# A change to a kernel

A Trainium2 kernel in raw Bass. Each change is traced through the code before it is run; then its result is given, and at the end why.

## The inputs

From the reference program:

~~~python
D_MODEL = 1024
BATCH = 1
SEQ = 512
DEPTH = 2
MEM_LEN = 256
EPS = 1e-6
ROPE_THETA = 500000.0
Q_BLOCK = 128
DIFF_HEADS = 8
DIFF_HEAD_DIM = 64
DIFF_V_DIM = 2 * DIFF_HEAD_DIM
DIFF_ROT_DIM = DIFF_HEAD_DIM // 4
DIFF_QK_WIDTH = DIFF_HEADS * 2 * DIFF_HEAD_DIM
DIFF_V_WIDTH = DIFF_HEADS * DIFF_V_DIM
DIFF_LAMBDA_STD = 0.1
MLA_HEADS = 8
MLA_Q_LORA = 512
MLA_KV_LORA = 256
MLA_NOPE_DIM = 64
MLA_ROPE_DIM = 32
MLA_V_DIM = 64
MLA_QK_DIM = MLA_NOPE_DIM + MLA_ROPE_DIM
MLA_V_WIDTH = MLA_HEADS * MLA_V_DIM
CROSS_HEADS = 4
CROSS_HEAD_DIM = 128
CROSS_WIDTH = CROSS_HEADS * CROSS_HEAD_DIM
N_BRANCHES = 3
FFN_HIDDEN = -(-8 * D_MODEL // (3 * 256)) * 256
IN_SIZES = (DIFF_QK_WIDTH, DIFF_QK_WIDTH, DIFF_V_WIDTH, MLA_Q_LORA, MLA_KV_LORA, MLA_ROPE_DIM, CROSS_WIDTH, N_BRANCHES * D_MODEL)
IN_COLS = sum(IN_SIZES)
IN_SPLIT_POINTS = tuple(sum(IN_SIZES[:j + 1]) for j in range(len(IN_SIZES) - 1))
kernel_name = "hybrid_diffattn_mla_memxattn_gated_trunk"
def setup_inputs(seed: int = 0) -> dict:
    key = jax.random.key(seed)
    ks = iter(jax.random.split(key, 32))
    def w(shape):
        return jax.random.normal(next(ks), shape, jnp.float32) * (shape[-2] ** -0.5)
    def gain(shape):
        return 1.0 + 0.02 * jax.random.normal(next(ks), shape, jnp.float32)
    x = jax.random.normal(next(ks), (BATCH, SEQ, D_MODEL), jnp.float32)
    mem = jax.random.normal(next(ks), (BATCH, MEM_LEN, D_MODEL), jnp.float32)
    offsets = jax.random.randint(next(ks), (BATCH, 1), 0, 1024, dtype=jnp.int32)
    positions = offsets + jnp.arange(SEQ, dtype=jnp.int32)[None, :]
    return {
        "x": x,
        "mem": mem,
        "positions": positions,
        "attn_norm_w": gain((DEPTH, D_MODEL)),
        "w_in": w((DEPTH, D_MODEL, IN_COLS)),
        "diff_lambda": DIFF_LAMBDA_STD * jax.random.normal(next(ks), (DEPTH, 4, DIFF_HEAD_DIM), jnp.float32),
        "diff_subln_w": gain((DEPTH, DIFF_V_DIM)),
        "w_o_diff": w((DEPTH, DIFF_V_WIDTH, D_MODEL)),
        "mla_q_norm_w": gain((DEPTH, MLA_Q_LORA)),
        "mla_w_uq": w((DEPTH, MLA_Q_LORA, MLA_HEADS * MLA_QK_DIM)),
        "mla_kv_norm_w": gain((DEPTH, MLA_KV_LORA)),
        "mla_w_ukv": w((DEPTH, MLA_KV_LORA, MLA_HEADS * (MLA_NOPE_DIM + MLA_V_DIM))),
        "w_o_mla": w((DEPTH, MLA_V_WIDTH, D_MODEL)),
        "mem_norm_w": gain((DEPTH, D_MODEL)),
        "w_mem_kv": w((DEPTH, D_MODEL, 2 * CROSS_WIDTH)),
        "w_o_cross": w((DEPTH, CROSS_WIDTH, D_MODEL)),
        "w_out": w((DEPTH, D_MODEL, D_MODEL)),
        "ffn_norm_w": gain((DEPTH, D_MODEL)),
        "w_gate_up": w((DEPTH, D_MODEL, 2 * FFN_HIDDEN)),
        "w_down": w((DEPTH, FFN_HIDDEN, D_MODEL)),
        "final_norm_w": gain((D_MODEL,)),
    }
def setup_inputs(seed=0):
    import zlib
    import numpy as np
    out = dict(_drawn_inputs(seed))
    spreads = {}
    factors = {'attn_norm_w': 2.793,
     'diff_subln_w': 4.478,
     'mla_q_norm_w': 8.0,
     'mla_kv_norm_w': 8.0,
     'mem_norm_w': 8.0,
     'ffn_norm_w': 2.901,
     'final_norm_w': 2.949}
    for name, (base, spread) in spreads.items():
        noise = np.random.default_rng([zlib.crc32(name.encode()), seed]).standard_normal(out[name].shape)
        drawn = base * np.exp(spread * noise) if base else spread * noise
        out[name] = __import__('jax').numpy.asarray(drawn.astype(out[name].dtype))
    for name, factor in factors.items():
        out[name] = (out[name] * factor).astype(out[name].dtype)
    return out
~~~

## The kernel

This version passes the check below. Parts that the changes do not touch are left out, as marked.

~~~python
import math
from contextlib import ExitStack
import numpy as np
import concourse.bass as bass
from concourse import mybir
F32 = mybir.dt.float32
F32R = mybir.dt.float32r
BF16 = mybir.dt.bfloat16
I32 = mybir.dt.int32
ACT = mybir.ActivationFunctionType
ALU = mybir.AluOpType
AX = mybir.AxisListType
P = 128
D = 1024
SEQ = 512
MEM = 256
DEPTH = 2
# ... lines 18 to 20 left out
NT = SEQ // P
NM = MEM // P
HEADS = 8
CROSS = 4
ROT_D, ROT_M = 16, 32
Q_LORA, KV_LORA = 512, 256
# ... lines 27 to 46 left out
CAUSAL = NT * (NT + 1) // 2 * P
G_ATTN, G_FFN, G_MEM, G_Q, G_KV, G_SUB, G_LAM, G_N = 0, 8, 16, 24, 28, 30, 31, 32
GAIN_COLS = DEPTH * G_N + KD
def q_off(t):
    return P * t * (t + 1) // 2
def k_off(j):
    return P * (NT * j - j * (j - 1) // 2)
class Tally:
    def __init__(self, sem, by, before=1, **stages):
        self.sem, self.by, self.start, total = sem, by, {}, 0
        for name, (per, steps) in stages.items():
            self.start[name] = (total, per)
            total += per * steps
        self.total, self.before = total, before
    def at(self, layer, stage, step=0, k=0):
        base, per = self.start[stage]
        return layer * self.total + step * per + (self.before + base + k)
    def index(self, layer, stage, step=0, k=0):
        base, per = self.start[stage]
        return layer * self.total + step * per + (base + k)
    def end(self, layers):
        return self.before + layers * self.total
def build_trunk(nc, x, mem, x_rows, positions, w_in, w_ckv, diff_lambda, w_o_diff, mla_w_uq, mla_w_ukv, w_o_mla, w_mem_kv,
                w_o_cross, w_out, w_gate_up, w_down, gain_cols, out, table_scratch, x_scratch, gate_scratch, rstd_scratch, v_scratch, c_scratch, q_latent, r_latent, k_latent):
    ctx = ExitStack()
    with ctx:
        def sem(name):
            return ctx.enter_context(nc.semaphore(name))
# ... lines 75 to 116 left out
        stat = {k: [here(f"{n}_{k}", [P, NT]) for n in ("top", "bias", "total", "inv")]
# ... lines 118 to 126 left out
        def at(name, offset, shape, dt=F32):
            return nc.alloc_sbuf_tensor_at(name, shape, dt, offset=base + offset)
# ... lines 129 to 143 left out
        T = 56 * KB
        p_a = at("p_a", T, [P, CAUSAL])
# ... lines 146 to 239 left out
        exp_done = Tally(sem("exp_done"), "act", C=(4, CROSS), B=(12, HEADS))
        prob_ready = Tally(sem("prob_ready"), "ve", C=(1, CROSS), B=(2, HEADS))
# ... lines 242 to 267 left out
        gate_stored = [Tally(sem(f"gate_stored{b}"), "act", A=(16, 1), Z=((0, 16)[b], 1), B=(16, HEADS - 1), L=((48, 32)[b], 1)) for b in range(2)]
        gate_n_stored = Tally(sem("gate_n_stored"), "act", N=(32, 1))
        gate_loaded = [Tally(sem(f"gate_loaded{b}"), "act", E=(96, 2)) for b in range(2)]
        gate_scaled = Tally(sem("gate_scaled"), "ve", E=(12, 2))
        mla_ready = Tally(sem("mla_ready"), "ve", Z=(3, 1))
        diff_ready = Tally(sem("diff_ready"), "ve", B=(2, HEADS))
        qk_hi = Tally(sem("qk_hi"), "act", B=(6, HEADS))
        qk_split = Tally(sem("qk_split"), "ve", B=(2, HEADS))
        x_stored = Tally(sem("x_stored"), "act", N1=(64, 1))
        x_loaded = Tally(sem("x_loaded"), "act", E=(16, 1))
        SSQ = dict(N1=(1, 1), A=(1, 1), B=(1, HEADS), N2=(1, 1))
        ssq_full = Tally(sem("ssq_full"), "pe", **SSQ)
        ssq_read = Tally(sem("ssq_read"), "act", **SSQ)
        rms_ready = Tally(sem("rms_ready"), "act", **SSQ)
        SQ = dict(C=(1, CROSS), F=(4, 2), H=(2, 4))
        sum_high = Tally(sem("sum_high"), "act", A=(1, 1), N2=(1, 1))
        sum_split = Tally(sem("sum_split"), "ve", A=(1, 1), N2=(1, 1))
        tile_ready = Tally(sem("tile_ready"), "ve", **SQ)
        sq_done = Tally(sem("sq_done"), "act", **SQ)
        sq_added = Tally(sem("sq_added"), "ve", 2, **SQ)
        rstd_done = Tally(sem("rstd_done"), "ve", N1=(1, 1))
        rstd_stored = Tally(sem("rstd_stored"), "act", N=(16, 1))
        rstd_loaded = Tally(sem("rstd_loaded"), "act", A=(16, 1))
        kv_done = Tally(sem("kv_done"), "pe", A=(3, 1))
        kv_squared = Tally(sem("kv_squared"), "act", A=(4, 1))
        kv_meaned = Tally(sem("kv_meaned"), "ve", A=(1, 1))
        kv_rooted = Tally(sem("kv_rooted"), "act", A=(2, 1))
        kv_ready = Tally(sem("kv_ready"), "ve", Z=(NT, 1))
        kv_flipped = Tally(sem("kv_flipped"), "pe", Z=(3, 1))
        a_squared = Tally(sem("a_squared"), "act", B=(2, HEADS))
        inv_ready = Tally(sem("inv_ready"), "ve", B=(1, HEADS))
        p_scaled = Tally(sem("p_scaled"), "act", B=(1, HEADS))
        a_added = Tally(sem("a_added"), "ve", B=(1, HEADS))
        a_high = Tally(sem("a_high"), "act", B=(1, HEADS))
        a_split = Tally(sem("a_split"), "ve", B=(1, HEADS))
        NORM = dict(A=(QT + KVT, 1), F=(4, 2), H=(2, 4))
        pair_ready = Tally(sem("pair_ready"), "ve", A=(QT, 1), F=(4, 2), H=(2, 4))
        pair_hi = Tally(sem("pair_hi"), "act", KD + 1, **NORM)
        pair_lo = Tally(sem("pair_lo"), "ve", KD + 1, **NORM)
        gl_ready = Tally(sem("gl_ready"), "ve", N1=(1, 1))
        mem_loaded = Tally(sem("mem_loaded"), "act", H=(32, 1))
        memh_hi = Tally(sem("memh_hi"), "act", N1=(KD, 1))
        memh_lo = Tally(sem("memh_lo"), "ve", N1=(KD, 1))
        outs_split_hi = Tally(sem("outs_split_hi"), "act", E=(16, 1))
        outs_split = Tally(sem("outs_split"), "ve", E=(16, 1))
        sig_ready = Tally(sem("sig_ready"), "act", E=(12, 2))
        od_used = Tally(sem("od_used"), "ve", E=(4, 2))
        om_used = Tally(sem("om_used"), "ve", E=(4, 2))
        oc_used = Tally(sem("oc_used"), "ve", E=(4, 2))
        mix_ready = Tally(sem("mix_ready"), "ve", E=(4, 2))
        mix_split_hi = Tally(sem("mix_split_hi"), "act", E=(4, 2))
        mix_split = Tally(sem("mix_split"), "ve", E=(4, 2))
        HID = dict(G=(2, FT // 2))
        gate_read = Tally(sem("gate_read"), "ve", **HID)
        silu_sig = Tally(sem("silu_sig"), "act", **HID)
        gate_used = Tally(sem("gate_used"), "ve", **HID)
        hid_ready = Tally(sem("hid_ready"), "ve", **HID)
        hid_split_hi = Tally(sem("hid_split_hi"), "act", **HID)
        hid_split = Tally(sem("hid_split"), "ve", **HID)
        const_step, const_ready = sem("const_step"), sem("const_ready")
        in_gain, in_mem, in_pos, in_lam = (sem(n) for n in ("in_gain", "in_mem", "in_pos", "in_lam"))
        in_x_row = [sem(f"in_x_row{t}") for t in range(NT)]
        in_x = [sem(f"in_x{quarter}") for quarter in range(4)]
        pre_act = sem("pre_act")
        pre_chain = sem("pre_chain")
        pre_vec, tables_stored, rope_ready = (sem(n) for n in ("pre_vec", "tables_stored", "rope_ready"))
        x_squared, x_rooted, x_root_ready, mem_squared, mem_added, mem_summed, mem_rooted, mem_sum_full, mem_rstd_done = (
            sem(n) for n in ("x_squared", "x_rooted", "x_root_ready", "mem_squared", "mem_added", "mem_summed", "mem_rooted", "mem_sum_full", "mem_rstd_done"))
# ... lines 336 to 341 stand in the diff
        tallies = [
            sq_done, sq_added, sum_high, sum_split, slot_hi, slot_done, tile_done, uq_copied, uq_split, ur_copied, ur_split, k_nope_copied, k_nope_split, q_stored, k_stored, latent_loaded, mv_high, mv_split, low_copied, om_done, score_full, bias_ready,
            exp_done, prob_ready, flip_full, flip_hi, flip_read, att_full, att_read, kv_copied,
            mla_ready, diff_ready, qk_hi, qk_split, x_stored, x_loaded, mem_loaded, xq_copied, v_copied, v_flipped, v_stored, v_loaded, v_high, v_split, xq_high, xq_split, xk_high, xk_split, c_flipped, c_stored, c_loaded, c_high, c_split, gate_copied, *gate_stored, gate_n_stored,
            *gate_loaded, gate_scaled, ssq_full, ssq_read, rms_ready, tile_ready, rstd_done, rstd_stored, rstd_loaded, kv_done,
            kv_squared, kv_meaned, kv_rooted, kv_ready, kv_flipped, a_squared, inv_ready, p_scaled, a_added, a_high, a_split, pair_ready, pair_hi, pair_lo, gl_ready, memh_hi, memh_lo,
            outs_split_hi, outs_split, sig_ready, od_used, om_used, oc_used, mix_ready,
            mix_split_hi, mix_split, gate_read, silu_sig, gate_used, hid_ready, hid_split_hi, hid_split,
            vec_step,
        ]
        def ring(stage, s, e=0):
            first, per = slot_done.start[stage]
            return (first + e * per + s) % 4
        def of_head(n, k):
            return ("Z", 0, (8, 0, 7)[k]) if n == 0 else ("B", n - 1, (0, 1, 3)[k])
        V, Q, K = range(3)
        def flip_of(h, k):
            return flip[k % 2]
        def half_of(h):
            return slice(64 * (h % 2), 64 * (h % 2) + 64)
        def rope_of(h):
            return slice(ROPE_M * (h % 4), ROPE_M * (h % 4) + ROPE_M)
        def start_counts(engine, by, started=()):
            for t in tallies:
                if t.by == by and t not in started:
                    engine.sem_inc(t.sem, 1)
        block = ctx.enter_context(nc.Block())
        @block.sync
        def _(sp):
            def load_x(quarter):
                k = slice(quarter * 2, (quarter + 1) * 2)
                sp.dma_start(xT[:, k, :], x[:, k, :]).then_inc(in_x[quarter], 16)
            def load_x_row(t):
                sp.dma_start(x_row[:, t, :], x_rows[:, t, :]).then_inc(in_x_row[t], 16)
            load_x(0)
            def slot(l, stage, step, s, *parts):
                sp.wait_ge(slot_lo.sem, slot_lo.at(l, stage, step, s - 1))
                assert len(parts) == 2
                half = ring(stage, s, step if stage == "B" else 0) % 2
                for col, src in parts:
                    sp.dma_start(raw[half][:, col:col + src.shape[1]], src).then_inc(raw_full[half], 16)
            def tiles(w, l, k0, k1, tile, width=P):
                v = w[l:l + 1, bass.ds(tile, 1), :, k0 * width:k1 * width]
                return v.rearrange("a t p c -> (a t p) c")
            def whole(w, l, tile):
                return (0, tiles(w, l, 0, 4, tile)), (4 * P, tiles(w, l, 4, 8, tile))
            def cross_slots(l, i):
                slot(l, "C", i, 0, *whole(w_in, l, i + (T_XQ + 1)))
                slot(l, "C", i, 1, *whole(w_mem_kv, l, i + 1))
                slot(l, "C", i, 2, *whole(w_mem_kv, l, i + (CROSS + 1)))
                slot(l, "C", i, 3, *whole(w_in, l, i + (T_CQ + 1)))
            def two_tiles(l, tile):
                return (0, tiles(mla_w_uq, l, 0, QT, tile)), (QT * P, tiles(mla_w_uq, l, 0, QT, tile + 1))
            def wide(l, half):
                return (0, tiles(mla_w_ukv, l, 0, 1, half, 512)), (512, tiles(mla_w_ukv, l, 1, 2, half, 512))
            def gate(l, i):
                return whole(w_in, l, T_GATE + i)
            def store_values(l, h):
                sp.wait_ge(v_flipped.sem, v_flipped.at(l, "B", h, 1))
                sp.wait_ge(v_loaded.sem, v_loaded.at(l, "B", h))
                sp.dma_start(v_scratch[h % 2, :, :], v_turned[:, :]).then_inc(v_stored.sem, 16)
            def load_values(l, h):
                sp.wait_ge(v_stored.sem, v_stored.at(l, "B", h, 16))
                sp.wait_ge(att_full.sem, att_full.at(l, "B", h - 1))
                blocks = v_scratch[h % 2, :, :].rearrange("(a j) (t b i) -> b j t a i", a=4, t=NT, b=4)
                for b in range(4):
                    rows = v_rows[h % 2][32 * b:32 * b + 32, :, :].rearrange("j t (a i) -> j t a i", a=4)
                    sp.dma_start(rows, blocks[b]).then_inc(v_loaded.sem, 16)
# ... lines 410 to 426 left out
                    sp.wait_ge(score_full.sem, score_full.at(l, "B", h - 1, 3))
# ... lines 428 to 516 left out
        def _(pool):
# ... lines 518 to 545 left out
            total = slot_lo.total * DEPTH
# ... lines 547 to 556 left out
            with pool.Fori(0, total // 4 - 1) as r:
# ... lines 558 to 561 left out
        def _(pe):
# ... lines 563 to 613 left out
                pe.wait_ge(flip_read.sem, flip_read.at(l, stage, step, k - 1) if stage == "B" or k else flip_read.at(l, stage, step, 0))
                return flip_of(step, k) if stage == "B" else flip[k % 2]
            def causal_scores(l, h, n):
                pe.wait_ge(exp_done.sem, exp_done.at(l, "B", h, 4 * n))
# ... lines 618 to 631 left out
            def causal_flip(l, h, n, part):
                p, k0 = (p_a, 0) if n == 0 else (p_b, 3)
                if part == 0:
                    pe.wait_ge(prob_ready.sem, prob_ready.at(l, "B", h, n + 1))
                fills = ((0,), (1,)) if part == 0 else ((2, 3),)
                for f, js in enumerate(fills):
                    k = k0 + 2 * part + f
                    b, col = flip_bank(l, "B", h, k), 0
                    for j in js:
                        for t in range(j, NT):
                            ins = nc.tensor.transpose(b[:, col:col + P], p[:, q_off(t) + j * P:q_off(t) + (j + 1) * P], ident[:, :])
# ... lines 643 to 645 left out
                pe.wait_ge(flip_read.sem, flip_read.at(l, "B", h, 6))
                pe.wait_ge(v_split.sem, v_split.at(l, "B", h, 1))
                pe.wait_ge(att_read.sem, att_read.at(l, "B", h, 1))
# ... lines 649 to 655 left out
                pe.wait_ge(flip_read.sem, flip_read.at(l, "B", h, 3))
                pe.wait_ge(att_read.sem, att_read.at(l, "B", h))
# ... lines 658 to 676 left out
            def latent_keys(l, banks):
                width = KV_LORA + ROPE_M
                pe.wait_ge(exp_done.sem, exp_done.at(l, "B", 0))
                pe.wait_ge(flip_read.sem, flip_read.at(l, "B", 0))
# ... lines 681 to 709 left out
                pe.wait_ge(a_split.sem, a_split.at(l, "B", h, 1))
                mm(proj[1][:, :], ones_r[:, :], sq_hi[:, :], start=True, stop=True).then_inc(ssq_full.sem, 1)
            def latent_scores(l, h):
                pe.wait_ge(latent_loaded.sem, latent_loaded.at(l, "B", h, 48))
# ... lines 714 to 721 left out
                    pe.wait_ge(diff_ready.sem, diff_ready.at(l, "B", h, 2))
                    head_squares(l, h - 1)
                pe.wait_ge(qk_split.sem, qk_split.at(l, "B", h, 2))
# ... lines 725 to 730 left out
                unit(l, "B", h, 2, 0, (v_copied, v_copied.at(l, "B", n, 1)), KD, h_rhs, w=w(2)).then_inc(slot_done.sem, 1)
                latent_attend(l, h)
                unit(l, "B", h, 3, 1, (diff_ready, diff_ready.at(l, "B", n, 1)), KD, h_rhs, w=w(3)).then_inc(slot_done.sem, 1)
# ... lines 734 to 736 left out
                unit(l, "B", h, 4, 0, None, 4, lambda k: h_rhs(k + 4), first=4 * P, start=False, w=w(4)).then_inc(slot_done.sem, 1)
                latent_scores(l, n)
                causal_attend(l, h)
            def last_head(l, h):
# ... lines 741 to 743 left out
                pe.wait_ge(diff_ready.sem, diff_ready.at(l, "B", h, 2))
                head_squares(l, h - 1)
                pe.wait_ge(qk_split.sem, qk_split.at(l, "B", h, 2))
# ... lines 747 to 759 left out
                pe.wait_ge(exp_done.sem, exp_done.at(l, "B", h + 1))
# ... lines 761 to 776 left out
            def cross_scores(l, i):
                pe.wait_ge(kv_copied.sem, kv_copied.at(l, "C", i, 1))
                pe.wait_ge(xq_copied.sem, xq_copied.at(l, "C", i, 1))
                pe.wait_ge(exp_done.sem, exp_done.at(l, "C", i))
# ... lines 781 to 795 left out
            def cross_flip(l, i):
                pe.wait_ge(prob_ready.sem, prob_ready.at(l, "C", i, 1))
                for j in range(NM):
                    b = flip_bank(l, "C", i, j)
                    for t in range(NT):
                        ins = nc.tensor.transpose(b[:, t * P:(t + 1) * P], p_a[:, t * MEM + j * P:t * MEM + (j + 1) * P], ident[:, :])
# ... lines 802 to 920 left out
                query_tiles(l, 3, (proj[1], att), ((diff_ready, diff_ready.at(l, "B", 0, 1)), (mla_ready, mla_ready.at(l, "Z", 0, 2))))
# ... lines 922 to 926 left out
                pe.wait_ge(ssq_read.sem, ssq_read.at(l, "B", 0))
# ... lines 928 to 955 left out
                                pe.wait_ge(ssq_read.sem, ssq_read.at(l, "B", HEADS))
# ... lines 957 to 1041 left out
        def _(act):
            sc = nc.scalar
# ... lines 1044 to 1047 left out
            def copy(out, in_):
                return sc.activation(out, in_, ACT.Copy)
# ... lines 1050 to 1068 left out
            def exps(l, stage, step, n, k, p, scale, first=0, last=NT):
                _, bias, total, _ = stat[k]
                act.wait_ge(bias_ready.sem, bias_ready.at(l, stage, step, n + 1))
                for t in range(first, last):
                    if stage == "C":
                        src, dst = score[t // 2][:, (t % 2) * MEM:(t % 2 + 1) * MEM], p[:, t * MEM:(t + 1) * MEM]
                    else:
                        src = score[{3: 0, 1: 1, 2: 2}[t]][:, 0:(t + 1) * P] if t else first_sum[:, :]
                        dst = p[:, q_off(t):q_off(t) + (t + 1) * P]
                    sc.activation(dst, src, ACT.Exp, bias=bias[:, t:t + 1], scale=scale,
                                  accum_out=total[:, t:t + 1]).then_inc(exp_done.sem, 1)
# ... lines 1080 to 1085 left out
                    act.wait_ge(att_full.sem, att_full.at(l, "B", h, n))
# ... lines 1087 to 1089 left out
                    act.wait_ge(flip_full.sem, flip_full.at(l, "B", h, k + 3))
# ... lines 1091 to 1095 left out
                act.wait_ge(att_full.sem, att_full.at(l, "B", h))
                act.wait_ge(v_loaded.sem, v_loaded.at(l, "B", h, 64))
                copy(v_hi[:, 0:NT - 1, :], v_rows[h % 2][:, 0:NT - 1, :]).then_inc(v_high.sem, 1)
            def query_nope(l, k, s, n, b):
                if n == 0:
                    act.wait_ge(tile_done.sem, tile_done.at(l, "Z", 0, s))
                else:
                    act.wait_ge(slot_done.sem, slot_done.at(l, "Z", 0, s + 1))
                copy(q_parts[k][:, 0, :], b[:, :]).then_inc(uq_copied.sem, 1)
            def key_nope(l, k, b):
                if k < 3:
                    act.wait_ge(tile_done.sem, tile_done.at(l, "Z", 0, k + 4))
                else:
                    act.wait_ge(slot_done.sem, slot_done.at(l, "Z", 0, 6))
                copy(k_parts[k][:, 0, :], b[:, :]).then_inc(k_nope_copied.sem, 1)
            def latent_value_high(l, t, b):
                if t < 3:
                    act.wait_ge(tile_done.sem, tile_done.at(l, "Z", 0, t + 7))
                else:
                    act.wait_ge(slot_done.sem, slot_done.at(l, "Z", 0, 7))
                copy(mv[:, :, t, 0:V_M], b[:, :].rearrange("p (h d) -> p h d", h=HEADS)).then_inc(mv_high.sem, 1)
            def query_turned(l, r):
                act.wait_ge(mla_ready.sem, mla_ready.at(l, "Z", 0, r + 1))
                copy(r_parts[r][:, 0, :], r_whole[r][:, :]).then_inc(ur_copied.sem, 1)
            def squares(l, stage, step, k, src):
                act.wait_ge(tile_ready.sem, tile_ready.at(l, stage, step, k + 1))
                act.wait_ge(sq_added.sem, sq_added.at(l, stage, step, k))
                scale = (Q_LORA if stage == "C" else D) ** -0.5
                sc.activation(square[:, :], src, ACT.Square, scale=scale).then_inc(sq_done.sem, 1)
            def rms(l, stage, step, k, sums=ssq, r=rstd):
                act.wait_ge(ssq_full.sem, ssq_full.at(l, stage, step, k + 1))
                sc.activation(r[:, :], sums[:, :], ACT.Ln, bias=eps[:, 0:1]).then_inc(ssq_read.sem, 1)
                act.wait_ge(ssq_read.sem, ssq_read.at(l, stage, step, k + 1))
                sc.activation(r[:, :], r[:, :], ACT.Exp, scale=-0.5).then_inc(rms_ready.sem, 1)
            def sum_hi_copy(added, dst, src):
                act.wait_ge(sq_added.sem, added)
                copy(dst[:, :], src[:, :]).then_inc(sum_high.sem, 1)
            def pair_high(l, stage, k, dst, step=0):
                act.wait_ge(pair_ready.sem, pair_ready.at(l, stage, step, k + 1))
                copy(dst, pair[:, k % 2, :]).then_inc(pair_hi.sem, 1)
            def query_high(l, h):
                act.wait_ge(diff_ready.sem, diff_ready.at(l, "B", h, 1))
                copy(q1[0:64, :], mid[0:64, :]).then_inc(qk_hi.sem, 1)
                copy(q2[64:P, :], mid[64:P, :]).then_inc(qk_hi.sem, 1)
            def key_high(l, h):
                act.wait_ge(diff_ready.sem, diff_ready.at(l, "B", h, 2))
                copy(k1[0:64, :], mid[0:64, :]).then_inc(qk_hi.sem, 1)
                copy(k2[64:P, :], mid[64:P, :]).then_inc(qk_hi.sem, 1)
                copy(k1[64:P, :], mid[0:64, :]).then_inc(qk_hi.sem, 1)
                copy(k2[0:64, :], mid[64:P, :]).then_inc(qk_hi.sem, 1)
            def outs_high(l, k):
                copy(outs_hi[:, k, :], outs[:, k, :]).then_inc(outs_split_hi.sem, 1)
            def att_mla(l, h):
                act.wait_ge(att_full.sem, att_full.at(l, "B", h, 1))
                copy(att_low[0:V_M, :], att[V_M:2 * V_M, :]).then_inc(low_copied.sem, 1)
            def att_square(l, h):
                act.wait_ge(att_full.sem, att_full.at(l, "B", h, 2))
                act.wait_ge(ssq_full.sem, ssq_full.at(l, "B", h))
                act.wait_ge(att_read.sem, att_read.at(l, "B", h, 1))
                sc.activation(a_sq[0:64, :], att[0:64, :], ACT.Square, scale=float(P) ** -0.5).then_inc(a_squared.sem, 1)
                sc.activation(sq_up[0:64, :], att[64:P, :], ACT.Square, scale=float(P) ** -0.5).then_inc(a_squared.sem, 1)
            def scale_first(l, h):
                act.wait_ge(inv_ready.sem, inv_ready.at(l, "B", h, 1))
                for t in range(NT):
                    s = p_b[:, q_off(t):q_off(t) + (t + 1) * P]
                    ins = sc.activation(s, s, ACT.Copy, scale=stat["d1"][3][:, t:t + 1])
                ins.then_inc(p_scaled.sem, 1)
            def att_sum_high(l, h):
                act.wait_ge(a_added.sem, a_added.at(l, "B", h, 1))
                copy(sq_hi[0:64, :], a_sq[0:64, :]).then_inc(a_high.sem, 1)
# ... lines 1166 to 1171 stand in the diff
                causal_high(l, h, 0, 0)
                act.wait_ge(flip_full.sem, flip_full.at(l, "B", h))
                exps(l, "B", h, 1, "d1", p_b, DIFF_SCALE)
                split_ahead(l, "B", h, 1, h)
                causal_high(l, h, 0, 1)
                scale_first(l, h)
                if h:
                    act.wait_ge(att_read.sem, att_read.at(l, "B", h))
                    outs_high(l, h - 1)
                act.wait_ge(flip_full.sem, flip_full.at(l, "B", h, 3))
                exps(l, "B", h, 2, "d2", p_a, DIFF_SCALE)
                split_ahead(l, "B", h, 2, h)
                query_high(l, n)
                copy_gate(l, "B", h, 2, 0, 0)
                split_ahead(l, "B", h, 3, h)
                att_mla(l, h)
                store_gate(l, "B", h, 0, h * 2 + GATES_B)
                values_high(l, h)
                causal_high(l, h, 1, 0)
                split_ahead(l, "B", h, 4, h)
                causal_high(l, h, 1, 1)
                key_high(l, n)
                copy_gate(l, "B", h, 4, 0, 1)
                att_square(l, h)
                store_gate(l, "B", h, 1, h * 2 + (GATES_B + 1))
                exps(l, "B", n, 0, "m", p_a, MLA_SCALE, last=2)
                att_sum_high(l, h)
            def last_head(l, h):
                exps(l, "B", h, 0, "m", p_a, MLA_SCALE, first=2)
                split_ahead(l, "L", 0, 0)
                rms(l, "B", h - 1, 0, proj[1])
                copy_gate(l, "L", 0, 0, 0, 0)
                causal_high(l, h, 0, 0)
                store_gate(l, "L", 0, 0, GATES_L)
                act.wait_ge(flip_full.sem, flip_full.at(l, "B", h))
                exps(l, "B", h, 1, "d1", p_b, DIFF_SCALE)
                split_ahead(l, "L", 0, 1)
                copy_gate(l, "L", 0, 1, 1, 1)
                causal_high(l, h, 0, 1)
                split_ahead(l, "L", 0, 2)
                scale_first(l, h)
                act.wait_ge(flip_full.sem, flip_full.at(l, "B", h, 3))
                exps(l, "B", h, 2, "d2", p_a, DIFF_SCALE)
                store_gate(l, "L", 0, 1, GATES_L + 1)
                copy_gate(l, "L", 0, 2, 0, 2)
                split_ahead(l, "L", 0, 3)
                att_mla(l, h)
                values_high(l, h)
                for k in SPLIT[6:9]:
                    outs_high(l, k)
                for b in range(2):
                    act.wait_ge(gate_stored[b].sem, gate_stored[b].at(l, "L"))
                act.wait_ge(gate_n_stored.sem, gate_n_stored.at(l, "N", 0, 32))
                act.wait_ge(q_stored.sem, q_stored.at(l, "Z", 0, 96))
                for e in range(2):
                    load_gates(l, 0, e)
                store_gate(l, "L", 0, 2, GATES_L + 2)
                causal_high(l, h, 1, 0)
                copy_gate(l, "L", 0, 3, 1, 3)
                split_ahead(l, "L", 0, 4)
                act.wait_ge(att_read.sem, att_read.at(l, "B", h))
                for k in SPLIT[9:11]:
                    outs_high(l, k)
                store_gate(l, "L", 0, 3, GATES_L + 3)
                causal_high(l, h, 1, 1)
                outs_high(l, SPLIT[11])
                act.wait_ge(att_read.sem, att_read.at(l, "B", h, 1))
# ... lines 1239 to 1247 left out
            def cross_step(l, i):
                exps(l, "C", i, 0, "m", p_a, CROSS_SCALE)
# ... lines 1250 to 1281 left out
            def first_tile(k):
                act.wait_ge(in_x[k // 2], 16)
                sc.activation(h_hi[:, k, :], xT[:, k, :], ACT.Copy, scale=gains[:, k:k + 1]).then_inc(pair_hi.sem, 1)
            def memory_tiles(l):
                if l == 0:
                    act.wait_ge(in_mem, 16)
                for k in range(KD):
                    c = l * G_N + G_MEM + k
                    sc.activation(mem_hi[:, k, :], memT[:, k, :], ACT.Copy, scale=gains[:, c:c + 1]).then_inc(memh_hi.sem, 1)
            sc.preload_act_table_set(LN_EXP)
# ... lines 1292 to 1307 left out
            def root(sums, r, squared, n, done):
                act.wait_ge(squared, n)
                sc.activation(r[:, :], sums[:, :], ACT.Ln, bias=eps[:, 0:1]).then_inc(squared, 1)
                act.wait_ge(squared, n + 1)
                sc.activation(r[:, :], r[:, :], ACT.Exp, scale=-0.5).then_inc(done, 1)
            def row_squares(rows, landed, sums, squared, t0, t1):
                for t in range(t0, t1):
                    act.wait_ge(landed[t], 16)
                    sc.activation(rows[:, t, :], rows[:, t, :], ACT.Square, scale=float(D) ** -0.5, accum_out=sums[:, t:t + 1]).then_inc(squared, 1)
            def memory_squares(k0, k1):
                for k in range(k0, k1):
                    sc.activation(mem_square[:, k, :], memT[:, k, :], ACT.Square, scale=float(D) ** -0.5).then_inc(mem_squared, 1)
# ... lines 1320 to 1361 left out
            def early_cross(l):
                split_ahead(l, "N", 0, 5)
                if l == 0:
                    act.wait_ge(pre_vec, 1)
                    sc.activation(lam_exp[:, :], lam_sum[:, :], ACT.Exp).then_inc(pre_act, 1)
            def sines():
                act.wait_ge(pre_vec, 2)
                for kind, (sin, cos) in enumerate(((sin_d, cos_d), (sin_m[:, :], cos_m[:, :]))):
                    sc.activation(sin, ang[:, kind, :], ACT.Sin)
                    ins = sc.activation(cos, ang[:, kind, :], ACT.Sin, scale=0.5)
                ins.then_inc(pre_act, 1)
                sc.preload_act_table_set(LN_EXP)
# ... lines 1374 to 1392 left out
            for l in range(DEPTH):
# ... lines 1394 to 1425 left out
                for t, b in enumerate(kv_bank):
# ... lines 1427 to 1430 left out
                    sc.activation(kv_square[:, t, :], b[:, 0:KV_LORA], ACT.Square, scale=float(KV_LORA) ** -0.5,
                                  accum_out=kv_mean[:, t:t + 1]).then_inc(kv_squared.sem, 1)
                act.wait_ge(kv_meaned.sem, kv_meaned.at(l, "A", 0, 1))
                sc.activation(kv_scale[:, :], kv_mean[:, :], ACT.Ln, bias=eps[:, 0:1]).then_inc(kv_rooted.sem, 1)
                act.wait_ge(kv_rooted.sem, kv_rooted.at(l, "A", 0, 1))
                sc.activation(kv_scale[:, :], kv_scale[:, :], ACT.Exp, scale=-0.5).then_inc(kv_rooted.sem, 1)
# ... lines 1437 to 1440 left out
                for k in range(KVT):
                    act.wait_ge(kv_flipped.sem, kv_flipped.at(l, "Z", 0, k + 1))
                    sc.activation(ckv_hi[:, k, :], score[1 + k][:, :], ACT.Copy, scale=gl[:, G_KV + k:G_KV + k + 1]).then_inc(pair_hi.sem, 1)
# ... lines 1444 to 1465 left out
                sc.activation(warm[:, :], eps[:, :], ACT.Sigmoid)
                for b in range(2):
                    act.wait_ge(gate_stored[b].sem, gate_stored[b].at(l, "L", 0, (48, 32)[b]))
                act.wait_ge(att_read.sem, att_read.at(l, "B", HEADS))
                act.dma_start(xT[:, :, :], (x_scratch if l else x)[:, :, :]).then_inc(x_loaded.sem, 16)
                outs_high(l, 7)
                for jj in range(2):
                    for e in range(4):
                        for g in range(3):
                            act.wait_ge(gate_scaled.sem, gate_scaled.at(l, "E", jj, 3 * e + g + 1))
                            one = 3 * (e % 2) + (1, 2, 0)[g]
                            sc.activation(gate_in[:, one, :], gate_in[:, one, :], ACT.Sigmoid).then_inc(sig_ready.sem, 1)
# ... lines 1478 to 1487 left out
                sc.preload_act_table_set(LN_EXP)
# ... lines 1489 to 1498 left out
                sc.activation(warm[:, :], eps[:, :], ACT.Sigmoid)
                def gate_up(t):
                    for e in range(2):
# ... lines 1502 to 1505 left out
                        sc.activation(sig_f[:, e, :], gate_n[:, :], ACT.Sigmoid).then_inc(silu_sig.sem, 1)
# ... lines 1507 to 1513 left out
                sc.preload_act_table_set(LN_EXP if l < DEPTH - 1 else SQRT)
# ... lines 1515 to 1540 left out
            for half in range(2):
                cols, pair_t, t = slice(half * HALF, (half + 1) * HALF), slice(2 * half, 2 * half + 2), 2 * half + 1
                act.wait_ge(half_added, half + 1)
                sc.activation(square[:, cols], xT[:, KD - 1, cols], ACT.Square, scale=float(D) ** -0.5).then_inc(half_squared, 1)
                act.wait_ge(ssq_full.sem, ssq_full.end(DEPTH) + half + 1)
                sc.activation(rstd[:, pair_t], ssq[:, pair_t], ACT.Sqrt, bias=eps[:, 0:1]).then_inc(rms_ready.sem, 1)
                act.wait_ge(y_rstd, half + 1)
                for part, (c0, c1) in enumerate(((0, D // 2), (D // 2, (KD - 1) * P))):
                    sc.activation(y_out[:, t, c0:c1], y_out[:, t, c0:c1], ACT.Copy, scale=rstd[:, t:t + 1]).then_inc(y_scaled[1], 1)
# ... lines 1550 to 1555 left out
        def _(ve):
# ... lines 1557 to 1559 left out
            state = {"origin": 0, "n": 0}
            def begin(l, stage, step=0):
                state["origin"], state["n"] = vec_step.at(l, stage, step), 0
            def end(stage):
                assert state["n"] == vec_step.start[stage][1], (stage, state["n"])
            def chain(ins):
                state["n"] += 1
                ins.then_inc(vec_step.sem, 1)
                ve.wait_ge(vec_step.sem, state["origin"] + state["n"])
# ... lines 1569 to 1572 left out
            def rope(dst, src, rows, cos, sin, mask, last):
                ve.wait_ge(last[0].sem, last[1])
                v.tensor_tensor(mid[rows, :], src[rows, :], cos[rows, :], ALU.mult)
                chain(v.stream_shuffle(rot[rows, :], src[rows, :], mask))
                chain(v.tensor_tensor(rot[rows, :], rot[rows, :], sin[rows, :], ALU.mult))
# ... lines 1578 to 1580 left out
                    ve.wait_ge(qk_hi.sem, qk_hi.at(l, "B", h, k + 1))
# ... lines 1582 to 1587 left out
                    ve.wait_ge(qk_hi.sem, qk_hi.at(l, "B", h, 3 if n == 0 else 6))
                    ins = v.tensor_tensor(k_lo[rows, :], mid[rows, :], k[rows, :].bitcast(F32), ALU.subtract)
                ins.then_inc(qk_split.sem, 1)
            def maxima(l, stage, step, n, k, scale):
                top, bias, _, _ = stat[k]
                if stage == "B":
# ... lines 1594 to 1599 left out
                    chain(ins)
                    chain(v.tensor_tensor(first_sum[:, :], score[1][:, 2 * P:3 * P], first_low[:, :], ALU.add))
# ... lines 1602 to 1609 left out
                chain(ins)
                v.tensor_scalar(bias[:, :], top[:, :], -scale, None, ALU.mult).then_inc(bias_ready.sem, 1)
            def invert(l, stage, step, n, k):
                _, _, total, inv = stat[k]
                ve.wait_ge(exp_done.sem, exp_done.at(l, stage, step, 4 * (n + 1)))
                chain(v.reciprocal(inv[:, :], total[:, :]))
            def invert_first(l, h):
                ve.wait_ge(exp_done.sem, exp_done.at(l, "B", h, 8))
                v.reciprocal(stat["d1"][3][:, :], stat["d1"][2][:, :]).then_inc(inv_ready.sem, 1)
            def normalise(p, inv, off, size):
                for t in range(NT):
                    s = p[:, off(t):off(t) + size(t)]
                    ins = v.tensor_scalar(s, s, inv[:, t:t + 1], None, ALU.mult)
                return ins
# ... lines 1624 to 1635 left out
                ve.wait_ge(v_high.sem, v_high.at(l, "B", h, 1))
                v.tensor_tensor(v_lo[:, 0:NT - 1, :], v_rows[h % 2][:, 0:NT - 1, :], v_hi[:, 0:NT - 1, :].bitcast(F32), ALU.subtract).then_inc(v_split.sem, 1)
            def turn_values(l, h):
                ve.wait_ge(v_copied.sem, v_copied.at(l, "B", h, 1))
                ve.wait_ge(v_stored.sem, v_stored.at(l, "B", h))
                v.transpose(v_turned[:, :], vT[:, :]).then_inc(v_flipped.sem, 1)
            def query_rope(l, r, b):
# ... lines 1643 to 1649 left out
                chain(v.stream_shuffle(rot[:, :], b[:, :], SHUF_M))
                chain(v.tensor_tensor(rot[:, :], rot[:, :], sin_m[:, :], ALU.mult))
# ... lines 1652 to 1660 left out
                ve.wait_ge(ur_copied.sem, ur_copied.at(l, "Z", 0, r + 1))
                v.tensor_tensor(r_parts[r][:, 1, :], r_whole[r][:, :], r_parts[r][:, 0, :].bitcast(F32), ALU.subtract).then_inc(ur_split.sem, 1)
            def key_nope_low(l, t, b):
                ve.wait_ge(k_nope_copied.sem, k_nope_copied.at(l, "Z", 0, t + 1))
                v.tensor_tensor(k_parts[t][:, 1, :], b[:, :], k_parts[t][:, 0, :].bitcast(F32), ALU.subtract).then_inc(k_nope_split.sem, 1)
            def key_turned(l):
                rows = slice(NOPE, NOPE + ROPE_M)
                ve.wait_ge(kv_flipped.sem, kv_flipped.at(l, "Z", 0, 3))
                ve.wait_ge(mla_ready.sem, mla_ready.at(l, "Z", 0, 2))
                chain(rope(k_turned, score[0], rows, cos_m, sin_m, SHUF_M, (qk_split, qk_split.at(l, "B", 0, 1))))
                chain(v.tensor_copy(mk[rows, 0, :], k_turned[rows, :]))
                v.tensor_tensor(mk[rows, 1, :], k_turned[rows, :], mk[rows, 0, :].bitcast(F32), ALU.subtract).then_inc(mla_ready.sem, 1)
            def att_mla(l, h):
                ve.wait_ge(low_copied.sem, low_copied.at(l, "B", h, 1))
                v.tensor_tensor(outs[half_of(h), 8 + h // 2, :], att[0:V_M, :], att_low[0:V_M, :], ALU.add).then_inc(att_read.sem, 1)
            def out_qk(l, h, which, b, last=None):
                stage, step, s = of_head(h, which)
                ve.wait_ge(slot_done.sem, slot_done.at(l, stage, step, s + 1))
                last = last or (qk_split, qk_split.at(l, "B", h, 1 if which == K else 0))
                rope(mid, b, slice(0, P), cos_d, sin_d, SHUF_D, last).then_inc(diff_ready.sem, 1)
            def rms(l, stage, k):
                ve.wait_ge(rms_ready.sem, rms_ready.at(l, stage, 0, k + 1))
            def newton(r, c0=0, n=SEQ, work=square, sums=ssq, step=chain):
                w, r, s = work[:, 0:n], r[:, c0:c0 + n], sums[:, c0:c0 + n]
                step(v.tensor_tensor(w, r, r, ALU.mult))
                step(v.scalar_tensor_tensor(w, s, EPS, w, ALU.add, ALU.mult))
                step(v.tensor_scalar(w, w, -0.5, 1.5, ALU.mult, ALU.add))
                return v.tensor_tensor(r, r, w, ALU.mult)
            def norm(l, stage, k0, src, gain, n, hi, lo):
                def low(k):
                    ve.wait_ge(pair_hi.sem, pair_hi.at(l, stage, 0, k0 + k + 1))
                    v.tensor_tensor(lo[:, k, :], pair[:, (k0 + k) % 2, :], hi[:, k, :].bitcast(F32), ALU.subtract).then_inc(pair_lo.sem, 1)
                for k in range(n):
                    if k >= 2:
                        ve.wait_ge(pair_lo.sem, pair_lo.at(l, stage, 0, k0 + k - 1))
                    v.scalar_tensor_tensor(pair[:, (k0 + k) % 2, :], src[:, k, :], gl[:, gain + k:gain + k + 1], rstd[:, :],
                                           ALU.mult, ALU.mult).then_inc(pair_ready.sem, 1)
                    if k:
                        low(k - 1)
                low(n - 1)
            def add_square(l, stage, step, k, acc):
                ve.wait_ge(sq_done.sem, sq_done.at(l, stage, step, k + 1))
                v.tensor_tensor(acc[:, :], acc[:, :], square[:, :], ALU.add).then_inc(sq_added.sem, 1)
                ve.wait_ge(sq_added.sem, sq_added.at(l, stage, step, k + 1))
            def sum_lo_rest(high, dst, src, hi):
                ve.wait_ge(sum_high.sem, high)
                v.tensor_tensor(dst[:, :], src[:, :], hi[:, :].bitcast(F32), ALU.subtract).then_inc(sum_split.sem, 1)
            def outs_low(l, k):
                ve.wait_ge(outs_split_hi.sem, outs_split_hi.at(l, "E", 0, SPLIT.index(k) + 1))
                v.tensor_tensor(outs_lo[:, k, :], outs[:, k, :], outs_hi[:, k, :].bitcast(F32), ALU.subtract).then_inc(outs_split.sem, 1)
            def both_maps(l, h):
                invert(l, "B", h, 2, "d2")
                chain(v.tensor_scalar(lam_scale[:, :], stat["d2"][3][:, :], gl[:, G_LAM:G_LAM + 1], None, ALU.mult))
                ve.wait_ge(p_scaled.sem, p_scaled.at(l, "B", h, 1))
                for t in range(NT):
                    s = slice(q_off(t), q_off(t) + (t + 1) * P)
                    ins = v.scalar_tensor_tensor(p_b[:, s], p_a[:, s], lam_scale[:, t:t + 1], p_b[:, s], ALU.mult, ALU.add)
                ins.then_inc(prob_ready.sem, 1)
            def square_add(l, h):
                ve.wait_ge(a_squared.sem, a_squared.at(l, "B", h, 2))
                v.tensor_tensor(a_sq[0:64, :], a_sq[0:64, :], sq_up[0:64, :], ALU.add).then_inc(a_added.sem, 1)
            def square_low(l, h):
                ve.wait_ge(a_high.sem, a_high.at(l, "B", h, 1))
                v.tensor_tensor(sq_hi[64:P, :], a_sq[0:64, :], sq_hi[0:64, :].bitcast(F32), ALU.subtract).then_inc(a_split.sem, 1)
            def out_diff(l, h):
                ve.wait_ge(rms_ready.sem, rms_ready.at(l, "B", h, 1))
                v.scalar_tensor_tensor(one(outs, h), att[:, :], gl[:, G_SUB:G_SUB + 1], rstd[:, :], ALU.mult, ALU.mult).then_inc(att_read.sem, 1)
# ... lines 1728 to 1735 stand in the diff
                    out_diff(l, h - 1)
                causal_low(l, h, 0, 0)
                invert_first(l, h)
                turn_values(l, n)
                causal_low(l, h, 0, 1)
                maxima(l, "B", h, 2, "d2", DIFF_SCALE)
                out_qk(l, n, Q, proj[1])
                both_maps(l, h)
                query_low(l, n)
                att_mla(l, h)
                values_low(l, h)
                if h:
                    outs_low(l, h - 1)
                causal_low(l, h, 1, 0)
                out_qk(l, n, K, proj[1])
                causal_low(l, h, 1, 1)
                key_low(l, n, lambda: maxima(l, "B", n, 0, "m", MLA_SCALE))
                square_add(l, h)
                square_low(l, h)
                end("B")
            def last_head(l, h):
                begin(l, "L")
                invert(l, "B", h, 0, "m")
                normalise(p_a, stat["m"][3], q_off, lambda t: (t + 1) * P).then_inc(prob_ready.sem, 1)
                maxima(l, "B", h, 1, "d1", DIFF_SCALE)
                out_diff(l, h - 1)
                causal_low(l, h, 0, 0)
                causal_low(l, h, 0, 1)
                invert_first(l, h)
                maxima(l, "B", h, 2, "d2", DIFF_SCALE)
                both_maps(l, h)
                att_mla(l, h)
                values_low(l, h)
                for k in SPLIT[6:9]:
                    outs_low(l, k)
                causal_low(l, h, 1, 0)
                for k in SPLIT[9:11]:
                    outs_low(l, k)
                causal_low(l, h, 1, 1)
                for k in SPLIT[11:14]:
                    outs_low(l, k)
                square_add(l, h)
                outs_low(l, SPLIT[14])
                square_low(l, h)
                scale_gates(l, 0, 0)
                out_diff(l, h)
                outs_low(l, SPLIT[15])
                end("L")
            def scale_gates(l, jj, e):
                b = e % 2
                ve.wait_ge(gate_loaded[b].sem, gate_loaded[b].at(l, "E", jj, 48 * (e // 2 + 1)))
                for g in (1, 2, 0):
                    t = gate_in[:, 3 * b + g, :]
                    v.tensor_tensor(t, t, rstd_x[:, :], ALU.mult).then_inc(gate_scaled.sem, 1)
            def cross_prob(l, i):
                maxima(l, "C", i, 0, "m", CROSS_SCALE)
                add_square(l, "C", i, 0, q_sum)
                if i == 0:
                    first_memory_low(l)
                    if l == 0:
                        lambda_sums()
                invert(l, "C", i, 0, "m")
                normalise(p_a, stat["m"][3], lambda t: t * MEM, lambda t: MEM).then_inc(prob_ready.sem, 1)
            def cross_low(l, i):
                for j in range(NM):
                    s = slice(j * SEQ, (j + 1) * SEQ)
                    flip_low(l, "C", i, j, pt_lo[:, s], flip[j][:, :], pt_hi[:, s])
            def first_memory_low(l):
# ... lines 1804 to 1908 left out
            def new_layer(l):
# ... lines 1910 to 1930 left out
                chain(v.memset(q_sum[:, :], 0.0))
# ... lines 1932 to 1950 left out
            for l in range(DEPTH):
# ... lines 1952 to 1986 left out
                chain(v.tensor_tensor(rstd_n2[:, :], rstd_n[:, :], rstd_n[:, :], ALU.mult))
# ... lines 1988 to 1996 left out
                chain(v.tensor_tensor(sin_d, sin_d, rstd_x[:, :], ALU.mult))
                ve.wait_ge(kv_rooted.sem, kv_rooted.at(l, "A", 0, 2))
                chain(v.tensor_tensor(kv_scale[:, :], kv_scale[:, :], rstd_n[:, :], ALU.mult))
# ... lines 2000 to 2033 left out
                for jj in range(2):
                    begin(l, "E", jj)
                    for e in range(4):
# ... lines 2037 to 2047 left out
                        chain(v.tensor_tensor(mix[:, :], mix[:, :], gates[2], ALU.add))
# ... lines 2049 to 2065 left out
                chain(newton(rstd))
                v.memset(x_sum[:, :], 0.0)
                end("N2")
                def gate_up(t):
                    begin(l, "G", t)
                    for e in range(2):
# ... lines 2072 to 2078 left out
                        chain(v.tensor_tensor(gated[:, :], gated[:, :], rstd[:, :], ALU.mult))
# ... lines 2080 to 2103 left out
            state["origin"], state["n"] = vec_step.end(DEPTH), 0
            gain = DEPTH * G_N + KD - 1
            for half in range(2):
# ... lines 2107 to 2116 left out
                v.reciprocal(rstd[:, t:t + 2], rstd[:, t:t + 2]).then_inc(y_rstd, 1)
# ... lines 2118 to 2176 left out
        args.append(nc.dram_tensor(name, (tiles, P, 2, SEQ), F32, kind="Internal").ap())
# ... lines 2178 to 2180 left out
~~~

## The check

Each version is built for the chip and then run in the instruction-level simulator with its race detector on. The run must end, and the outputs must be finite and agree with the reference within bounds. A version can fail by a data race, a semaphore race, a deadlock, NaN or inf, wrong values, a read of memory that it has not written, or a refusal by the build. The simulator fills memory that was never written with NaN and refuses most reads of bytes that still belong to an earlier tile. The race detector takes semaphore waits and drains, with what follows from them, as order. Queue order serves between TensorE's matmuls and transposes, except in the row-tile case below; on another engine it does not order a compute instruction's write after an earlier compute instruction's read, whatever the distance. It also counts as data races, when nothing orders them, two engines on one PSUM bank and 32-partition quadrant, reads included; two matmuls from different row tiles of one tiling mode into one bank and quadrant; and two Pool instructions in which different Q7 cores both read or both write the same 16 partitions, the cores being counted from each operand's start partition. A wait on an engine's compute instruction covers its earlier compute instructions. Most reads of SBUF or PSUM bytes last written under another tensor's name are refused, padding included.

## Change 1, to the kernel above

~~~diff
--- before.py
+++ after.py
@@ -336,6 +336,7 @@
         n_sum_high, n_sum_split = sem("n_sum_high"), sem("n_sum_split")
         half_done, half_added, half_squared = (sem(n) for n in ("half_done", "half_added", "half_squared"))
         y_ready, y_flipped, y_copied, y_rstd, stored = (sem(n) for n in ("y_ready", "y_flipped", "y_copied", "y_rstd", "stored"))
+        first_inverted, first_scaled = sem("first_inverted"), sem("first_scaled")
         y_scaled = [sem("y_scaled0"), sem("y_scaled1")]
         vec_step = Tally(sem("vec_step"), "ve", N1=(4, 1), C=(2, CROSS), A=(1, 1), P=(17, 1), B=(16, HEADS - 1), L=(9, 1),
                          E=(4, 2), N2=(4, 1), G=(2, FT // 2))
@@ -1166,6 +1167,12 @@
             def head(l, h):
                 n = h + 1
                 exps(l, "B", h, 0, "m", p_a, MLA_SCALE, first=2 if h else 0)
+                if h == 0:
+                    act.wait_ge(first_inverted, l + 1)
+                    for t in range(2):
+                        s = p_a[:, q_off(t):q_off(t) + (t + 1) * P]
+                        ins = sc.activation(s, s, ACT.Copy, scale=stat["m"][3][:, t:t + 1])
+                    ins.then_inc(first_scaled, 1)
                 split_ahead(l, "B", h, 0, h)
                 if h:
                     rms(l, "B", h - 1, 0, proj[1])
@@ -1728,8 +1735,19 @@
             def head(l, h):
                 n = h + 1
                 begin(l, "B", h)
-                invert(l, "B", h, 0, "m")
-                normalise(p_a, stat["m"][3], q_off, lambda t: (t + 1) * P).then_inc(prob_ready.sem, 1)
+                if h:
+                    invert(l, "B", h, 0, "m")
+                    normalise(p_a, stat["m"][3], q_off, lambda t: (t + 1) * P).then_inc(prob_ready.sem, 1)
+                else:
+                    _, _, total, inv = stat["m"]
+                    ve.wait_ge(exp_done.sem, exp_done.at(l, "B", 0, 4))
+                    v.reciprocal(inv[:, :], total[:, :]).then_inc(first_inverted, 1)
+                    ve.wait_ge(first_inverted, l + 1)
+                    s = p_a[:, q_off(3):q_off(3) + SEQ]
+                    chain(v.tensor_scalar(s, s, inv[:, 3:4], None, ALU.mult))
+                    ve.wait_ge(first_scaled, l + 1)
+                    s = p_a[:, q_off(2):q_off(2) + 3 * P]
+                    v.tensor_scalar(s, s, inv[:, 2:3], None, ALU.mult).then_inc(prob_ready.sem, 1)
                 out_v(l, n, 0)
                 maxima(l, "B", h, 1, "d1", DIFF_SCALE)
                 if h:
~~~

### Trace

1. The diff, in order.
 - Hunk 1 creates two plain semaphores, `first_inverted` and `first_scaled`, outside `tallies`.
 - Hunk 2, ScalarE `head`: for h == 0, after the four exps, it waits on `first_inverted` and scales p_a blocks t = 0, 1 in place by `stat["m"][3]`. The second copy increments `first_scaled`.
 - Hunk 3, VectorE `head`: for h > 0 the old pair stays. For h == 0 the reciprocal increments `first_inverted`, block 3 is scaled through `chain`, `first_scaled` is awaited, and block 2 is scaled and increments `prob_ready`.
 - No PSUM bank, pool tag or shape changes.

2. Do the slices cover p_a exactly once? `q_off(t)` gives 0, 128, 384, 768 for t = 0..3, and CAUSAL is 1280. ScalarE takes 0:128 and 128:384. VectorE takes `q_off(3):q_off(3) + SEQ` = 768:1280 and `q_off(2):q_off(2) + 3 * P` = 384:768. The scalars are columns 0, 1, 3 and 2 of inv. Every query block is scaled once by its own column, as `normalise` did, so the values agree up to rounding.

3. Does the build's step count still hold? `vec_step` gives B 16 steps per head, and `end("B")` asserts it. The old path chained once, in `invert`; `normalise` does not chain. The h == 0 path uses `then_inc(first_inverted, 1)` on the reciprocal and chains block 3 once. One chain in both arms keeps 16. At `chain`, n becomes 1 and the wait is for origin + 1, which that same instruction supplies. The assert is satisfied.

4. Are the semaphore values right? Neither semaphore is in `tallies`, so `start_counts` does not raise it, and both start at zero like the other plain ones. Layer 0: one reciprocal makes `first_inverted` 1, and both waits ask for 1. The last of the two ScalarE copies makes `first_scaled` 1, and VectorE asks for 1. Layer 1: both reach 2, and the waits ask for 2. Heads 1 to 6 touch neither, and head 7 goes through `last_head`. Each semaphore has a single incrementing engine.

5. Could the layer 1 increments race with layer 0 waits? VectorE's layer 1 reciprocal follows its layer 0 wait on `first_scaled`, and that increment follows ScalarE's layer 0 wait on `first_inverted`. ScalarE's layer 1 increment follows its layer 1 wait on VectorE's reciprocal, which stands after VectorE's layer 0 wait in program order. Both are ordered.

6. Is there a cycle? ScalarE issues all four exps (`first=2 if h else 0` gives 0 for h = 0) and then blocks on `first_inverted`. VectorE needs `exp_done.at(l, "B", 0, 4)`, whose four increments are already issued by then. It issues the reciprocal, scales block 3 and blocks on `first_scaled`, which ScalarE's two copies supply with no further need. Could VectorE, before its head, need something ScalarE does after the exps? The next ScalarE line is `split_ahead(l, "B", 0, 0)`, which feeds a B unit, and VectorE first meets a B unit at `out_v(l, n, 0)` after the new block. The end of the Z stage on VectorE is left out, so nothing is claimed about it beyond that; the printed lines show no cycle.

7. Is ScalarE's read of p_a ordered after its own exp writes? The Trainium skill's VectorE page warns that a same-engine read-after-write is not made safe by queue position, and names a ScalarE accumulator case too. Here VectorE's wait covers all four exps of head 0, the reciprocal's increment comes after that wait, and ScalarE waits on the increment. The path exp → `exp_done` → reciprocal → `first_inverted` → copy closes p_a. The same path orders the inv operand that ScalarE reads as `scale`.

8. Is VectorE's own read of inv ordered? The `[P,1]` scalar read straight after its write is the stale case that warning describes. The line `ve.wait_ge(first_inverted, l + 1)` sits between the reciprocal and the block 3 multiply, replacing the wait that `chain` gave. Total's accumulator columns are covered by the `exp_done` wait. The read is closed.

9. Does TensorE see all four blocks? `causal_flip` part 0 waits for `prob_ready.at(l, "B", h, n + 1)`, with n = 0 the first increment of the head. That comes from block 2's multiply, issued after the wait on `first_scaled`; it covers both ScalarE copies, since a wait on an engine's compute instruction covers its earlier compute instructions. Block 3 was completed by its chain wait. The count per head remains 2, the other increment coming from `both_maps`. The first flip, j = 0, reads columns 0, 128, 384 and 768, all ordered.

10. Do later writers collide with the new readers?
 - p_a is next written by `exps(l, "B", h, 2, "d2", p_a, ...)`, behind `flip_full.at(l, "B", h, 3)`, which TensorE raises after `prob_ready`; the copies and multiplies precede that.
 - inv of "m" is next written by head 1's `invert`. VectorE has waited for ScalarE's reads through `first_scaled`, and its own block 2 read is covered by later chain waits such as those inside `maxima`.
 - total of "m" is next written by the `exps(l, "B", n, 0, ...)` at the end of ScalarE's head; the reciprocal's read of it lies before `first_inverted`, already awaited there.
 - At entry, the reciprocal's overwrite of inv stands where `invert` stood, after the same `exp_done` wait.

11. Are the operands legal, and do the new semaphores fit? `sc.activation(s, s, ACT.Copy, scale=...)` is the form `scale_first` uses on p_b, with a per-partition pointer operand that the skill's ScalarE page allows. All operands are in SBUF, with p_a and the stat columns starting at partition 0, so no PSUM collision arises. The tally list holds about 101 semaphores and the printed plain ones bring it to roughly 150, well short of 256 with two more. No SBUF is added.

12. Weighing: no fault emerges. The riskiest new access is TensorE's transpose of p_a columns 0:384, now written by ScalarE while `prob_ready` comes from VectorE. `ve.wait_ge(first_scaled, l + 1)` ahead of the block 2 multiply closes it. The forecast is that the version passes; the residue is the unseen VectorE lines just before head 0.

Verdict before the run: it passes the check (chance of passing: 93 in 100).

### Result

The version passed the check. It also gave the right result on a Trainium2 chip.

## Why change 1 passed

A near version deadlocked:

~~~text
DeadlockException: Deadlock detected!
simulate(): machine quiescent with 46 timeline(s) still parked — deadlock:
  core 0 I-10434: parked on SemWait { wait: SyncWait { sync_type: semaphore, id: 120, ant_name: Some("bias_ready"), wait_mode: sem_ge_imm, wait_value: Some(7), wait_reg: None }, receive_overhead_ns: 8 }
  core 0 I-13683: parked on SemWait { wait: SyncWait { sync_type: semaphore, id: 245, ant_name: Some("vec_step"), wait_mode: sem_ge_imm, wait_value: Some(33), wait_reg: None }, receive_overhead_ns: 7 }
[cut]
~~~

From that version to this one:

~~~diff
--- before.py
+++ after.py
@@ -1745,9 +1745,8 @@
                     ve.wait_ge(first_inverted, l + 1)
                     s = p_a[:, q_off(3):q_off(3) + SEQ]
-                    v.tensor_scalar(s, s, inv[:, 3:4], None, ALU.mult)
+                    chain(v.tensor_scalar(s, s, inv[:, 3:4], None, ALU.mult))
                     ve.wait_ge(first_scaled, l + 1)
                     s = p_a[:, q_off(2):q_off(2) + 3 * P]
                     v.tensor_scalar(s, s, inv[:, 2:3], None, ALU.mult).then_inc(prob_ready.sem, 1)
-                    state["n"] += 1
                 out_v(l, n, 0)
                 maxima(l, "B", h, 1, "d1", DIFF_SCALE)
~~~

The place most easily broken is the step count of VectorE's `vec_step`. The tally reserves 16 steps for each B head, `chain` both increments the semaphore and advances `state["n"]`, and `end("B")` compares only `state["n"]` with 16. The replaced `invert` held one `chain`, so the h == 0 arm must make one real increment. `chain(v.tensor_scalar(s, s, inv[:, 3:4], None, ALU.mult))` makes it, and waits for its own value.

The near version raised `state["n"]` by hand with `state["n"] += 1` and left block 3's multiply without an increment. The build's assert was met, but the semaphore stayed one short. The next chained instruction on VectorE then waited for one more than had been supplied; the message shows a park on `vec_step` at 33. The number fits the code: B of `vec_step` starts at 31 in layer 0, the raised count made the next wait 33, and only 32 had been supplied. A park on `bias_ready` at 7 fits ScalarE waiting for the increment that ends `maxima`, behind chained instructions that VectorE did not get past.

The data stay ordered too: `ve.wait_ge(first_scaled, l + 1)` stands before block 2's multiply, whose `prob_ready` increment releases `causal_flip`, and `first_inverted` follows the wait for all four exps. The rule on the count comes from the code; the message confirms it.

The trace in hindsight. The forecast was right. Step 3 decided it: it counted one `chain` in each arm and noted that the instruction itself supplies the awaited value. Step 6 set aside the left-out end of the Z stage on VectorE, and step 12 kept the unseen lines before head 0 as its residue; the simulator run settles that doubt for the checker, and the correct chip result agrees with it. Step 10's later chain waits in `maxima` rest on partly printed lines. Step 11's total of semaphores was approximate, and its "well short of 256" is not borne out: the message gives `vec_step` the id 245, so fewer ids may be free than that total suggests. The build accepted the two more.

To carry over. When a change replaces a chained block in a kernel that counts steps in both Python and a semaphore, check that each counted step has a real increment, since an assert on the Python count alone misses a shortfall.
